# A change to a kernel

A Trainium2 kernel in raw Bass. Each change is traced through the code before it is run; then its result is given, and at the end why.

## The inputs

From the reference program:

~~~python
D_MODEL = 1024
BATCH = 1
SEQ = 512
DEPTH = 4
N_MIXERS = 3
N_NSA = (DEPTH + 2) // 3
N_SGU = (DEPTH + 1) // 3
N_POOL = DEPTH // 3
RMS_EPS = 1e-6
LN_EPS = 1e-5
NEG_INF = -1e30
FORCE_SCORE = 1e9
NSA_HEADS = 16
NSA_KV_GROUPS = 4
NSA_HPG = NSA_HEADS // NSA_KV_GROUPS
NSA_HEAD_DIM = D_MODEL // NSA_HEADS
CMP_BLOCK = 32
CMP_STRIDE = 16
CMP_HIDDEN = 4 * NSA_HEAD_DIM
SEL_BLOCK = 64
SEL_TOPN = 16
WINDOW = 512
NSA_QBLOCK = 64
NSA_IN = NSA_HEADS * NSA_HEAD_DIM + 6 * NSA_KV_GROUPS * NSA_HEAD_DIM + 3 * NSA_HEADS
ROPE_THETA = 500000.0
ROPE_DIM = NSA_HEAD_DIM // 4
SGU_GROUPS = 8
SGU_WIDTH = D_MODEL
SGU_GROUP_DIM = SGU_WIDTH // SGU_GROUPS
SGU_CHUNK = 128
POOL_WINDOWS = (2, 4, 8, 16)
POOL_GROUPS = len(POOL_WINDOWS)
POOL_WIDTH = D_MODEL
POOL_GROUP_DIM = POOL_WIDTH // POOL_GROUPS
FFN_HIDDEN = -(-8 * D_MODEL // (3 * 256)) * 256
kernel_name = 'hybrid_nsa_gmlp_pool_swiglu_trunk'
~~~

The reference program's inputs, by name, type and shape:

~~~text
x: float32 [1, 512, 1024]
positions: int32 [1, 512]
mix_norm: float32 [4, 1024]
ffn_norm: float32 [4, 1024]
final_norm: float32 [1024]
nsa_w_in: float32 [2, 1024, 2608]
nsa_cmp_pos_k: float32 [2, 32, 64]
nsa_cmp_k_w1: float32 [2, 2048, 256]
nsa_cmp_k_w2: float32 [2, 256, 64]
nsa_cmp_pos_v: float32 [2, 32, 64]
nsa_cmp_v_w1: float32 [2, 2048, 256]
nsa_cmp_v_w2: float32 [2, 256, 64]
nsa_w_out: float32 [2, 1024, 1024]
sgu_w_in: float32 [1, 1024, 2048]
sgu_ln_g: float32 [1, 1024]
sgu_ln_b: float32 [1, 1024]
sgu_w_s: float32 [1, 8, 128, 128]
sgu_b_s: float32 [1, 8, 128]
sgu_w_out: float32 [1, 1024, 1024]
pool_w_in: float32 [1, 1024, 1024]
pool_w_grp: float32 [1, 4, 256, 256]
pool_scale: float32 [1, 1024]
pool_w_out: float32 [1, 1024, 1024]
ffn_w_gate_up: float32 [4, 1024, 5632]
ffn_w_down: float32 [4, 2816, 1024]
~~~

## The kernel

This version passes the check below. Parts that the changes do not touch are left out, as marked.

~~~python
from contextlib import ExitStack
import numpy as np
import concourse.bass as bass
from concourse import mybir
F32 = mybir.dt.float32
F32R = mybir.dt.float32r
BF16 = mybir.dt.bfloat16
I32 = mybir.dt.int32
ALU = mybir.AluOpType
ACT = mybir.ActivationFunctionType
AX = mybir.AxisListType
P = 128
S = 512
D = 1024
MT = D // P
TT = S // P
HEADS, GROUPS, DH = 16, 4, 64
NCMP = 32
# ... lines 19 to 21 left out
RING = 4
# ... lines 23 to 26 left out
RMS_EPS, LN_EPS, NEG = 1e-6, 1e-5, -1e30
ROPE_THETA, ROPE_DIM = 500000.0, 16
# ... lines 29 to 31 left out
(KC, VC, KS, KWIN, W1K, W1V, W2, Q, GATE, V, NSA_OUT) = (0, 2, 4, 6, 8, 12, 16, 17, 25, 26, 30)
SGU_V, SGU_WS, SGU_U, SGU_OUT = 0, 8, 9, 17
POOL_Z, POOL_GRP, POOL_OUT = 0, 8, 10
TWO_PI = (6.28125, 0.0019340515136718750, 1.2556659146e-6)
# ... lines 36 to 41 stand in the diff
                  ("invf", 1), ("anyvalid", 1), ("corr", 4 * POOL_PAD)):
    PAR[_name] = _at
    _at += _n
PAR_COLS = _at
CON = {"ident": 0, "swap": 128, "causal": 256, "tril": 384, "cmask": 512, "end": 512 + TT * P}
# ... lines 47 to 61 left out
        self.norms = 2 * len(mixers) + 1
# ... lines 63 to 72 left out
VW = DH + 1
# ... lines 74 to 100 left out
def build(nc, x_in, positions, stream, params, consts, b_s, out, mixers=MIXERS):
    plan = Plan(mixers)
    ctx = ExitStack()
    with ctx:
        home = {}
        def sb(name, shape, dt):
            t = ctx.enter_context(nc.sbuf_tensor(name, shape, dt))
            home[name] = nc.sbuf_base - 4 * int(np.prod(shape[1:]))
            return t
        def over(name, shape, base, at):
            return nc.alloc_sbuf_tensor_at(name, shape, F32, offset=home[base] + 4 * at)
        def sem(name):
            return ctx.enter_context(nc.semaphore(name))
# ... lines 114 to 123 left out
        big = sb("big", [P, 2 * GROUPS * KCW], F32)
        tmp_all = sb("tmp", [P, TT * 2 * GROUPS * VW], F32)
        rstat = sb("rstat", [P, S + 2 * TT], F32)
        vstat = sb("vstat", [P, S + 2 * TT], F32)
        work = sb("work", [P, 2, S], F32)
        work2 = sb("work2", [P, 2, S], F32)
# ... lines 130 to 133 left out
        ident = sb("ident", [P, P], F32)
        tril = sb("tril", [P, P], BF16)
        ones = sb("ones", [P, P], F32R)
# ... lines 137 to 139 left out
        cmask_b = sb("cmask_b", [P, TT, P], BF16)
        kc_hi = sb("kc_hi", [P, P], F32R)
        kc_lo = sb("kc_lo", [P, P], F32R)
        gates = sb("gates", [P, TT, 3, HEADS], F32)
        nmax = sb("nmax", [P, 4, 4], F32)
# ... lines 145 to 150 stand in the diff
        vbd2 = over("vbd2", [P, 4 * VW], "sm_hi", S)
        vbd3 = over("vbd3", [P, 4 * VW], "sm_lo", S)
        bank = [ctx.enter_context(nc.psum_tensor(f"bank{i}", [P, S], F32)) for i in range(4)]
        pair = ctx.enter_context(nc.psum_tensor("bank45", [P, 2, S], F32))
        bank += [pair[:, 0, :], pair[:, 1, :]]
        bank += [ctx.enter_context(nc.psum_tensor(f"bank{i}", [P, S], F32)) for i in (6, 7)]
# ... lines 157 to 170 left out
        sq_hi = sm_hi[:, 0:2, :].rearrange("p a b -> p (a b)")
        sq_lo = sm_lo[:, 0:2, :].rearrange("p a b -> p (a b)")
# ... lines 173 to 176 left out
        bias_t = work[:, :, :].rearrange("p a b -> p (a b)")
# ... lines 178 to 183 stand in the diff
            return t[:, m, :] if type(m) is int else t[:, bass.ds(m, 1), :].rearrange("p o t -> p (o t)")
# ... lines 185 to 188 left out
        raw_full = [sem(f"raw_full{i}") for i in range(RAW)]
        par_full, con_full, pos_full, x_full, bs_full = (sem(n) for n in (
            "par_full", "con_full", "pos_full", "x_full", "bs_full"))
        out_done = sem("out_done")
        w_hi_ready, w_lo_ready = sem("w_hi_ready"), sem("w_lo_ready")
        block_done = sem("block_done")
# ... lines 195 to 203 stand in the diff
            "con_ready", "ones_ready", "rope_step", "rope_sin"))
        tab_ready = sem("tab_ready")
        rq_hi_ready, rq_lo_ready, swapped, rot_b, rotated = (sem(n) for n in (
            "rq_hi_ready", "rq_lo_ready", "swapped", "rot_b", "rotated"))
        kc_rows, key_hi_ready, key_lo_ready = sem("kc_rows"), sem("key_hi_ready"), sem("key_lo_ready")
        kc_pad = sem("kc_pad")
        cm_full, cm_hi_ready, cm_lo_ready = sem("cm_full"), sem("cm_hi_ready"), sem("cm_lo_ready")
        ch_full, ch_hi_ready = sem("ch_full"), sem("ch_hi_ready")
        kcmp_hi, vcmp_full = sem("kcmp_hi"), sem("vcmp_full")
        vbd_zero, vbd_ready, val_ones = sem("vbd_zero"), sem("vbd_ready"), sem("val_ones")
        gate_turned, gate_ready, gate_masked = sem("gate_turned"), sem("gate_ready"), sem("gate_masked")
        q_hi_ready, q_lo_ready = sem("q_hi_ready"), sem("q_lo_ready")
        score_ready, max_ready, cmax_ready, prob_ready = (sem(n) for n in (
            "score_ready", "max_ready", "cmax_ready", "prob_ready"))
        prob_t, pt_act, pt_dve, pv_done = sem("prob_t"), sem("pt_act"), sem("pt_dve"), sem("pv_done")
        den_step, cs_scaled, w_scaled, cs_added, osum_ready = (sem(n) for n in (
# ... lines 220 to 233 left out
        norm_of_mixer = lambda l: 2 * l
# ... lines 235 to 246 left out
        def wait_x(eng, n, m):
            if n == 0:
                eng.wait_ge(x_full, 16)
            else:
                eng.wait_ge(taken, plan.norm_blocks(n) + m + 1)
# ... lines 252 to 269 left out
            sp.wait_ge(out_done, 16 * MT)
# ... lines 271 to 287 stand in the diff
                    gp.wait_ge(kc_rows, 16 * a + 8 * (v + 1))
                    rows = bass.AP(tensor=big, offset=v * GROUPS * KCW + 2 * k0,
                                   ap=[[2 * GROUPS * KCW, P], [2, 4], [KCW, GROUPS], [16, NCMP]])
                    at = PAR["pos"] + 32 * plan.mixers[l][1] + 16 * v + k0
                    bias = bass.AP(tensor=par, offset=at, ap=[[PAR_COLS, P], [1, 4], [0, GROUPS], [0, NCMP]])
# ... lines 293 to 299 stand in the diff
                gp.memset(vbd3[:, :], 0.0).then_inc(vbd_zero, 1)
                gp.wait_ge(cm_lo_ready, 8 * (a + 1))
                gp.memset(vc_f[:, DH:VW], 1.0).then_inc(vbd_zero, 1)
                gp.wait_ge(vbd_zero, 4 * (a + 1))
                gp.wait_ge(vcmp_full, a + 1)
# ... lines 305 to 308 left out
            def attention(l, a):
                for i in range(ITEMS):
                    e = ITEMS * a + i
                    gp.wait_ge(cs_scaled, e + 1)
                    wait_past(gp, osum_t, e)
                    nc.gpsimd.tensor_tensor(osum, branch[:, 0, :], branch[:, 1, :], ALU.add).then_inc(cs_added, 1)
                    gp.wait_ge(w_scaled, e + 1)
                    gp.wait_ge(cs_added, e + 1)
# ... lines 317 to 327 left out
        def _(act):
            def split(b, slot=None):
# ... lines 330 to 332 left out
                act.wait_ge(raw_full[k], 16 * (nth + 1) if nth is not None else (b - k) * 8 + 16)
                if not (type(b) is int and b < RING):
                    act.wait_ge(block_done, b - RING + 1)
                nc.scalar.activation(w_hi[:, slot, :], raw[:, k, :], ACT.Copy).then_inc(w_hi_ready, 1)
            def split_after(b, slot):
                split(b + AHEAD, (slot + AHEAD) % RING)
# ... lines 339 to 350 stand in the diff
                with act.Fori(0, MT // RING) as i:
                    for k in range(RING):
                        split_after(i * RING + (b0 + k), (s0 + k) % RING)
                        xs_high(n, i * RING + k)
            def ffn(l):
                n = norm_of_ffn(l)
                def hidden_tile(t, b, slot, first=False):
# ... lines 358 to 363 stand in the diff
                    act.wait_ge(hid_full, t + 1)
                for p, tiles in enumerate(PARTS):
                    up, down = plan.part_block(l, p)
                    s0 = up % RING
                    t0 = HIDDEN_TILES * l + 8 * p
                    def pair(i):
                        for k in range(2):
                            hidden_tile(i * 2 + (t0 + k), i * 4 + (up + 2 * k), (s0 + 2 * k) % RING,
                                 p == 0 and k == 0 and type(i) is int)
                            nc.scalar.activation(hid_hi[:, bass.ds(i * 2 + k, 1), :], tmp[:, 3:4, :], ACT.Copy
# ... lines 374 to 380 stand in the diff
                        pair(i)
                    s0d = down % RING
                    with act.Fori(0, MT // RING) as i:
# ... lines 384 to 393 left out
            def nsa(l, a):
                B = plan.mix[l]
                n = norm_of_mixer(l)
                def post(j):
# ... lines 398 to 403 left out
                    for half in range(2):
                        g = 2 * (j % 2) + half
                        src = rt[64 * half:64 * half + 64, :]
                        if j < KS:
# ... lines 408 to 410 left out
                            nc.scalar.activation(kc2[0:64, v, g, 0:S], src, ACT.Copy).then_inc(kc_rows, 1)
                            nc.scalar.activation(kc2[64:128, v, g, 0:S - 1], src[:, 1:S], ACT.Copy
                                                 ).then_inc(kc_rows, 1)
                        else:
                            r = (j - KS) // 2
                            for h in (half, 1 - half):
                                nc.scalar.activation(key_hi[64 * h:64 * h + 64, r, g, :], src, ACT.Copy
                                                     ).then_inc(key_hi_ready, 1)
                def cm_high(c):
# ... lines 420 to 431 stand in the diff
                        post(j - 1)
# ... lines 433 to 479 left out
            def attention(l, a):
# ... lines 481 to 488 left out
                def exponents(p):
# ... lines 490 to 493 left out
                    else:
                        w = P * (t_of(i) + 1)
                        wait_past(act, prob_t, p0 + p - 3)
                        for j in range(n):
                            last = nc.scalar.activation(prob[:, p % 4, bass.ts(j, w)], bank[p % 2][:, bass.ts(j, w)],
                                                        ACT.Exp, bias=nmax[:, p % 4, j:j + 1])
                        last.then_inc(prob_ready, 1)
# ... lines 501 to 506 left out
                for s in range(STEPS):
# ... lines 508 to 513 left out
                            queries_high(a, i)
                    for i in items_at(s, LAST_W, OUT_T):
# ... lines 516 to 525 stand in the diff
                        split_after(b, b % RING)
                    if half == 0:
                        act.wait_ge(norm_step, 5 * (n + 1))
                    act.wait_ge(block_done, B + 4 * half + 4)
                    for t in range(TT):
                        src = bank[4 + t] if half else bank[(B + t) % RING]
                        nc.scalar.activation(sgu_v[:, t, bass.ts(half, S)], src[:, :],
                                             ACT.Gelu_apprx_tanh, scale=rcol[:, t, 0:1]).then_inc(v_gelu, 1)
                split_after(B + SGU_WS, (B + SGU_WS) % RING)
                act.wait_ge(ln_var, 1)
                nc.scalar.activation(lstd[:, 1, :], lstd[:, 0, :], ACT.Sqrt).then_inc(ln_std, 1)
                for m in range(MT):
# ... lines 538 to 540 left out
                    act.wait_ge(mix_full, m + 1)
                    nc.scalar.activation(mix_hi[:, m, :], tmp[:, 3, :], ACT.Copy).then_inc(mix_hi_ready, 1)
# ... lines 543 to 554 stand in the diff
                    if n % 4 == 0:
                        b = B + POOL_GRP + n // 4
# ... lines 557 to 569 left out
            nc.scalar.activation(ident[:, :], con[:, CON["ident"]:CON["ident"] + P], ACT.Copy).then_inc(con_ready, 1)
            nc.scalar.activation(tril[:, :], con[:, CON["tril"]:CON["tril"] + P], ACT.Copy).then_inc(con_ready, 1)
            nc.scalar.activation(swap[:, :], con[:, CON["swap"]:CON["swap"] + P], ACT.Copy).then_inc(con_ready, 1)
            nc.scalar.activation(ident_b[:, :], con[:, CON["ident"]:CON["ident"] + P], ACT.Copy
                                 ).then_inc(con_ready, 1)
            nc.scalar.activation(causal_b[:, :], con[:, CON["causal"]:CON["causal"] + P], ACT.Copy
                                 ).then_inc(con_ready, 1)
            nc.scalar.activation(cmask_b[:, :, :].rearrange("p a b -> p (a b)"),
                                 con[:, CON["cmask"]:CON["cmask"] + TT * P], ACT.Copy).then_inc(con_ready, 1)
            act.wait_ge(rope_step, ROPE_STEPS)
            nc.scalar.activation(rope[:, 1, :], tmp[:, 1, :], ACT.Sin).then_inc(rope_sin, 1)
            nc.scalar.activation(rope[:, 0, :], tmp[:, 2, :], ACT.Sin).then_inc(rope_sin, 1)
            a = 0
            for l, (kind, _) in enumerate(plan.mixers):
# ... lines 584 to 586 left out
                elif kind == "sgu":
                    sgu(l)
# ... lines 589 to 596 stand in the diff
                k = slot % RAW
                dve.wait_ge(w_hi_ready, b + 1)
                nc.vector.tensor_tensor(w_lo[:, slot, :], raw[:, k, :], f32(w_hi[:, slot, :]), ALU.subtract
# ... lines 600 to 602 left out
            def xs_low(n, m, at):
                dve.wait_ge(xs_hi_ready, at + 1)
# ... lines 605 to 613 stand in the diff
                nc.vector.tensor_tensor(t, y, y, ALU.mult).then_inc(sem_, 1)
                dve.wait_ge(sem_, base + 2)
                nc.vector.tensor_tensor(t, t, v, ALU.mult).then_inc(sem_, 1)
                dve.wait_ge(sem_, base + 3)
                nc.vector.tensor_scalar(t, t, -0.5, 1.5, ALU.mult, ALU.add).then_inc(sem_, 1)
                dve.wait_ge(sem_, base + 4)
                nc.vector.tensor_tensor(y, y, t, ALU.mult).then_inc(sem_, 1)
# ... lines 621 to 633 stand in the diff
            def out_projection(l):
                n, b0 = norm_of_ffn(l), plan.out_block(l)
                s0 = b0 % RING
                with dve.Fori(0, MT // RING) as i:
# ... lines 638 to 646 left out
            def ffn(l):
                n = norm_of_ffn(l)
                last = n + 1 == plan.norms - 1
                for p, tiles in enumerate(PARTS):
# ... lines 651 to 653 left out
                    def pair(i):
                        for k in range(2):
                            t, b, slot = i * 2 + (t0 + k), i * 4 + (up + 2 * k), (s0 + 2 * k) % RING
# ... lines 657 to 662 stand in the diff
                            split_after(b + 1, (slot + 1) % RING)
                            dve.wait_ge(block_done, b + 2)
                            nc.vector.tensor_tensor(tmp[:, 2, :], bank[(slot + 1) % RING][:, :], rrow, ALU.mult
# ... lines 666 to 673 left out
                            nc.vector.tensor_tensor(hid_lo[:, h, :], tmp[:, 3:4, :], f32(hid_hi[:, h, :]),
# ... lines 675 to 681 stand in the diff
                        pair(i)
                    s0d = down % RING
                    with dve.Fori(0, MT // RING) as i:
# ... lines 685 to 696 left out
            def nsa(l, a):
                B = plan.mix[l]
# ... lines 699 to 712 left out
                def finish(j):
# ... lines 714 to 731 left out
                    if j >= KS:
                        r = (j - KS) // 2
                        dve.wait_ge(rotated, rho + 1)
                        for half in range(2):
                            g = 2 * (j % 2) + half
                            src = rt[64 * half:64 * half + 64, :]
                            dve.wait_ge(key_hi_ready, 16 * a + 4 * (j - 4) + 2 * half + 1)
                            for h in (half, 1 - half):
                                nc.vector.tensor_tensor(key_lo[64 * h:64 * h + 64, r, g, :], src,
                                                        f32(key_hi[64 * half:64 * half + 64, r, g, :]),
                                                        ALU.subtract).then_inc(key_lo_ready, 1)
                def cm(c):
                    v = c // 4
                    dve.wait_ge(cm_full, 8 * a + c + 1)
                    dve.wait_ge(cm_hi_ready, 8 * a + c + 1)
# ... lines 747 to 753 stand in the diff
                    b, slot = B + j, (B + j) % RING
                    split_after(b, slot)
# ... lines 756 to 761 stand in the diff
                        dve.wait_ge(tab_ready, 2 * (a + 1))
# ... lines 763 to 898 left out
            def sgu(l):
                B, n = plan.mix[l], norm_of_mixer(l)
                def mask_weights():
                    b = B + SGU_WS
                    low = tril[:, :].unsqueeze(1).broadcast_to([P, 8, P])
                    dve.wait_ge(w_hi_ready, b + 1)
# ... lines 905 to 911 stand in the diff
                        if half == 0 and j == 2:
                            norm(n)
# ... lines 914 to 917 left out
                    for t in range(TT):
                        dve.wait_ge(v_gelu, 4 * half + t + 1)
                        nc.vector.bn_stats(bnst[:, t, half, :], sgu_v[:, t, bass.ts(half, S)]).then_inc(taken, 1)
# ... lines 921 to 925 left out
                nc.vector.tensor_scalar(lstd[:, 0, :], mv[:, :, 1], LN_EPS, None, ALU.add).then_inc(ln_var, 1)
                dve.wait_ge(ln_std, 1)
                rsqrt_steps(lstd[:, 0, :], lstd[:, 1, :], lstd[:, 2, :], ln_step, TT)
# ... lines 929 to 934 stand in the diff
                    nc.vector.scalar_tensor_tensor(
                        out=bias_t[:, bass.ts(g, P)], in0=bank[4 + g // 4][:, bass.ts(g % 4, P)],
                        scalar=col("ln_b", g), in1=bs_t[:, bass.ts(g, P)], op0=ALU.mult, op1=ALU.add
                    ).then_inc(bias_ready if g < 7 else taken, 1)
                for m in range(MT):
# ... lines 940 to 942 left out
                    nc.vector.tensor_tensor(tmp[:, 0, :], bank[b % RING][:, :], rrow, ALU.mult).then_inc(taken, 1)
                    dve.wait_ge(mixed, m + 1)
                    dve.wait_ge(taken, B + SGU_U)
                    nc.vector.scalar_tensor_tensor(
# ... lines 947 to 949 left out
                        op0=ALU.mult, op1=ALU.add).then_inc(sv_ready, 1)
                    dve.wait_ge(sv_ready, m + 1)
                    dve.wait_ge(u_gelu, m + 1)
                    nc.vector.tensor_tensor(tmp[:, 3, :], tmp[:, 1, :], tmp[:, 2, :], ALU.mult).then_inc(mix_full, 1)
                    dve.wait_ge(mix_full, m + 1)
                    dve.wait_ge(mix_hi_ready, m + 1)
                    nc.vector.tensor_tensor(mix_lo[:, m, :], tmp[:, 3, :], f32(mix_hi[:, m, :]), ALU.subtract
                                            ).then_inc(mix_lo_ready, 1)
                out_projection(l)
            def pool(l):
# ... lines 960 to 966 stand in the diff
                for z in range(MT):
                    b, m = B + z, MT - 1 - z
# ... lines 969 to 974 stand in the diff
                    nc.vector.tensor_tensor(bufs[0][:, POOL_PAD:], bank[b % RING][:, :], rrow, ALU.mult
# ... lines 976 to 988 left out
                    nc.vector.tensor_tensor(head, head, par[:, at:at + POOL_PAD], ALU.mult).then_inc(pool_step, 1)
# ... lines 990 to 1025 left out
            for i in range(3):
                angle_step(6 + i, nc.vector.scalar_tensor_tensor(out=ang, in0=turn, scalar=-TWO_PI[i], in1=ang,
                                                                 op0=ALU.mult, op1=ALU.add))
            angle_step(9, nc.vector.tensor_scalar(tmp[:, 1, :], ang, PI_F, -PI_F, ALU.min, ALU.max))
            angle_step(10, nc.vector.tensor_scalar(turn, ang, float(np.pi / 2), None, ALU.add))
            angle_step(11, nc.vector.tensor_scalar(aux, turn, float(np.pi), -2.0 * float(np.pi), ALU.is_gt,
# ... lines 1032 to 1039 stand in the diff
                    nsa(l, a)
                    a += 1
                elif kind == "sgu":
                    sgu(l)
                else:
# ... lines 1045 to 1052 stand in the diff
        @block.tensor
        def _(pe):
            def mm(out_, w, v, start, stop):
                return nc.tensor.matmul(out_, w, v, start=start, stop=stop)
# ... lines 1057 to 1066 left out
            def project(b, slot, nk, mov, ready=None, opened=False, before=None, order=None):
# ... lines 1068 to 1072 left out
                for k in order:
                    if before is not None:
                        before(k)
                    if ready is not None:
                        pe.wait_ge(ready[0], ready[1] + k + 1)
                    last = mm3(bank[slot][:, :], wslot(slot, k * P), mov(k), k == order[0], k == order[-1])
                last.then_inc(block_done, 1)
            xs = lambda k: (xs_hi[:, k, :], xs_lo[:, k, :])
# ... lines 1081 to 1095 stand in the diff
                for k in range(RING):
                    project(b0 + k, (s0 + k) % RING, MT, mix, ready if k == 0 else None,
                            before=before if k == 0 else None, order=order)
                with pe.Fori(1, MT // RING) as i:
                    for k in range(RING):
                        project(i * RING + (b0 + k), (s0 + k) % RING, MT, mix)
            def ffn(l):
                n = norm_of_ffn(l)
                for p, tiles in enumerate(PARTS):
# ... lines 1105 to 1108 left out
                    if p == 0:
                        project(up, s0, MT, xs, (xs_lo_ready, MT * n))
# ... lines 1111 to 1116 stand in the diff
                            project(i * RING + (up + k), (s0 + k) % RING, MT, xs)
                    s0d = down % RING
                    with pe.Fori(0, MT // RING) as i:
# ... lines 1120 to 1122 left out
            def swap_rows(rho):
                pe.wait_ge(rq_lo_ready, rho + 1)
                if not (type(rho) is int and rho == 0):
# ... lines 1126 to 1132 stand in the diff
                    return mm3(bank[banks[t]][:, :], x_t, wslot((b0 + j) % RING, kk * S, S), k == 0, k == 7)
                for j in range(4):
                    pe.wait_ge(w_lo_ready, b0 + j + 1)
                    if j == 0 and ready is not None:
                        pe.wait_ge(xs_lo_ready, ready + 2)
                        for t in range(TT):
                            pe.wait_ge(taken, b0 - RING + t + 1)
                            for kk in range(2):
                                last = part(j, kk, t)
                    else:
                        for kk in range(2):
                            if ready is not None:
                                pe.wait_ge(xs_lo_ready, ready + 2 * j + kk + 1)
# ... lines 1146 to 1153 stand in the diff
                for j in range(W1K):
# ... lines 1155 to 1162 stand in the diff
                for j in range(W1K, W2):
                    b, slot = B + j, (B + j) % RING
                    v, half = (j - W1K) // 4, j % 2
                    open_block(b)
                    dst = bank[slot if not half else (slot - 1) % RING][:, 0:P]
                    for k in range(8):
# ... lines 1169 to 1171 left out
                        last = mm3(dst, wslot(slot, k * P), (cm_hi[:, v, bass.ts(kt, P)], cm_lo[:, v, bass.ts(kt, P)]),
                                   kt == 0, kt == 15)
                    last.then_inc(block_done, 1)
# ... lines 1175 to 1179 left out
                for q in range(2):
                    last = mm3(bank[6][:, 0:DH], (ch_hi[:, 2 + q, :], ch_lo[:, 2 + q, :]),
                               wslot(slot, 2 * P + q * DH, DH), q == 0, q == 1)
                last.then_inc(block_done, 1)
# ... lines 1184 to 1190 left out
                def turn_gates():
                    pe.wait_ge(taken, B + V)
                    for t in range(TT):
                        last = nc.tensor.transpose(bank[(B + V) % RING][:, bass.ts(t, P)],
# ... lines 1195 to 1201 stand in the diff
                pe.wait_ge(gate_ready, TT * (a + 1))
# ... lines 1203 to 1205 left out
                def scores(p):
# ... lines 1207 to 1210 left out
                    if first == 0:
                        pe.wait_ge(q_lo_ready, 2 * (i0 + i + 1))
                        mm(dst[:, 0:P], ident_b[:, :], cmask_b[:, t, :], True, False)
                        for j in range(4):
                            q = q_home[g][:, j, bass.ts(t, P)]
                            mm(dst[:, bass.ts(j, NCMP)], q, kc_hi[:, bass.ts(g, NCMP)], False, False)
                            last = mm(dst[:, bass.ts(j, NCMP)], q, kc_lo[:, bass.ts(g, NCMP)], False, j == 3)
                    else:
                        w = P * (t + 1)
                        for k in range(n):
# ... lines 1221 to 1224 left out
                            last = mm(dst[:, bass.ts(k * (t + 1) + t, P)], ident_b[:, :], causal_b[:, :], False, True)
                    last.then_inc(score_ready, 1)
                def turn(p):
                    pe.wait_ge(prob_ready, p0 + p + 1)
                    wait_copied(pe, a, p - 2)
                    for k in range(pack_width(p) // P):
                        last = nc.tensor.transpose(bank[2 + p % 2][:, bass.ts(k, P)], prob[:, p % 4, bass.ts(k, P)],
                                                   ident[:, :])
                    last.then_inc(prob_t, 1)
                def products(p):
# ... lines 1235 to 1237 left out
                    if first == 0:
# ... lines 1239 to 1242 left out
                        last = mm(bank[4][:, 0:4 * VW], pt[:, p % 4, 0:P], vbd[g], True, True)
                    else:
                        if first == 5:
                            wait_past(pe, w_scaled, i0 + i)
                        for k in range(n):
                            br, j = (first + k - 1) // 4, (first + k - 1) % 4
                            for kb in range(t + 1):
                                last = mm(bank[5 + br][:, bass.ts(j, VW)], pt[:, p % 4, bass.ts(k * (t + 1) + kb, P)],
                                          val[:, kb, g + GROUPS * br, :], kb == 0, kb == t)
                    last.then_inc(pv_done, 1)
                def turn_out(i):
                    pe.wait_ge(osum_ready, i0 + i + 1)
                    wait_past(pe, o_lo_ready, i0 + i)
                    for m in range(2):
                        last = nc.tensor.transpose(bank[7][:, bass.ts(m, P)], osum[:, bass.ts(m, P)], ident[:, :])
# ... lines 1258 to 1273 left out
                        pe.wait_ge(o_lo_ready, i0 + ITEMS)
# ... lines 1275 to 1282 stand in the diff
                    if m < RING:
# ... lines 1284 to 1287 left out
                def mixing(q):
# ... lines 1289 to 1293 left out
                    for t in range(TT):
                        last = mm(bank[6 + q % 2][:, bass.ts(t, P)], sgu_v[:, t, bass.ts(q, P)],
                                  ws[:, bass.ts(q, P)], True, True)
                    last.then_inc(mixed, 1)
# ... lines 1298 to 1300 left out
                for h in range(2):
                    last = mm(bank[4 + h][:, :], f32(ones[:, :]), ws[:, bass.ts(h, S)], True, True)
                last.then_inc(row_sums, 1)
# ... lines 1304 to 1310 left out
            def pool(l):
                B = plan.mix[l]
                n0 = norm_of_mixer(l)
                for z in range(MT):
# ... lines 1315 to 1320 stand in the diff
                    if n % 4 == 0:
# ... lines 1322 to 1324 left out
                    for c in range(2):
                        k = 2 * (m // 2) + c
                        pe.wait_ge(d_lo, MT - k)
                        last = mm3(dst[:, :], wslot(b % RING, (2 * q + c) * P), hid(k), c == 0, c == 1)
                    last.then_inc(grp_done if n % 4 < 3 else block_done, 1)
# ... lines 1330 to 1333 left out
            for l, (kind, _) in enumerate(plan.mixers):
# ... lines 1335 to 1339 left out
                else:
# ... lines 1341 to 1346 stand in the diff
    return _pad(b)
# ... lines 1348 to 1351 left out
def _stream(i, mixers, total):
    out = []
    for l, (kind, j) in enumerate(mixers):
# ... lines 1355 to 1380 left out
        both = np.stack([gate, lin], axis=1)
# ... lines 1382 to 1389 left out
def _params(i):
# ... lines 1391 to 1406 left out
    half = ROPE_DIM // 2
# ... lines 1408 to 1415 left out
def _consts():
# ... lines 1417 to 1419 left out
    half = ROPE_DIM // 2
# ... lines 1421 to 1431 left out
def kernel(mixers=MIXERS, **inputs):
# ... lines 1433 to 1435 left out
    plan = Plan(mixers)
# ... lines 1437 to 1452 left out
~~~

## The check

Each version is built for the chip and then run in the instruction-level simulator with its race detector on. The run must end, and the outputs must be finite and agree with the reference within bounds. A version can fail by a data race, a semaphore race, a deadlock, NaN or inf, wrong values, a read of memory that it has not written, or a refusal by the build. The simulator fills memory that was never written with NaN and refuses most reads of bytes that still belong to an earlier tile. The race detector takes semaphore waits and drains, with what follows from them, as order. Queue order serves between TensorE's matmuls and transposes, except in the row-tile case below; on another engine it does not order a compute instruction's write after an earlier compute instruction's read, whatever the distance. It also counts as data races, when nothing orders them, two engines on one PSUM bank and 32-partition quadrant, reads included; two matmuls from different row tiles of one tiling mode into one bank and quadrant; and two Pool instructions in which different Q7 cores both read or both write the same 16 partitions, the cores being counted from each operand's start partition. A wait on an engine's compute instruction covers its earlier compute instructions. Most reads of SBUF or PSUM bytes last written under another tensor's name are refused, padding included.

## Change 1, to the kernel above

~~~diff
--- before.py
+++ after.py
@@ -36,6 +36,7 @@
 ROUND = 1.5 * 2.0 ** 23
 PI_F = 3.1415925
 ROPE_STEPS = 13
+SQUARES = 2 * MT - 2
 PAR = {}
 _at = 0
 for _name, _n in (("gn", 9 * MT), ("ln_g", MT), ("ln_b", MT), ("pool_scale", MT), ("pos", 2 * 2 * 16),
@@ -145,6 +146,7 @@
         rden = sb("rden", [P, 3, 4], F32)
         bnst = sb("bnst", [P, TT, 2, 6], F32)
         mv = sb("mv", [P, TT, 2], F32)
+        ncols = sb("ncols", [P, 2, 2 * TT], F32)
         lstd = sb("lstd", [P, 4, TT], F32)
         attn = over("attn", [P, MT, S], "xs_lo", 0)
         branch = over("branch", [P, 4, 4 * DH], "xs_hi", 4 * S)
@@ -178,6 +180,8 @@
         bs_t = work2[:, :, :].rearrange("p a b -> p (a b)")
         con = big[:, 0:CON_COLS]
         rrow, rcol = rstat[:, 0:S], rstat[:, S:S + 2 * TT].rearrange("p (t c) -> p t c", c=2)
+        rstd, vcol, ncol = rstat[:, S:S + 2 * TT], ncols[:, 0, :], ncols[:, 1, :]
+        diag = vstat[:, 0:S].rearrange("p (t q) -> p t q", t=TT)
         def f32(ap):
             return ap.bitcast(F32)
         def tile(t, m):
@@ -195,9 +199,9 @@
         taken = sem("taken")
         xs_hi_ready, xs_lo_ready = sem("xs_hi_ready"), sem("xs_lo_ready")
         sq_step = sem("sq_step")
-        sq_hi_ready, sq_lo_ready = sem("sq_hi_ready"), sem("sq_lo_ready")
         norm_sum, var_ready, std_ready, norm_step = (sem(n) for n in (
             "norm_sum", "var_ready", "std_ready", "norm_step"))
+        diag_ready, row_sum, row_ready = sem("diag_ready"), sem("row_sum"), sem("row_ready")
         silu_ready, hid_full = sem("silu_ready"), sem("hid_full")
         hid_hi_ready, hid_lo_ready = sem("hid_hi_ready"), sem("hid_lo_ready")
         con_ready, ones_ready, rope_step, rope_sin = (sem(n) for n in (
@@ -271,17 +275,20 @@
         @block.gpsimd
         def _(gp):
             def squares(n):
-                base = (2 * MT - 1) * n
+                base = SQUARES * n
                 wait_x(gp, n, 0)
                 if n:
-                    gp.wait_ge(norm_step, 5 * n)
+                    gp.wait_ge(norm_sum, n)
                 gp.tensor_tensor(work[:, 0, :], x[:, 0, :], x[:, 0, :], ALU.mult).then_inc(sq_step, 1)
-                with gp.Fori(1, MT) as m:
+                with gp.Fori(1, MT - 1) as m:
                     wait_x(gp, n, m)
                     gp.wait_ge(sq_step, 2 * m + base - 1)
                     gp.tensor_tensor(work2[:, 0, :], tile(x, m), tile(x, m), ALU.mult).then_inc(sq_step, 1)
                     gp.wait_ge(sq_step, 2 * m + base)
                     gp.tensor_tensor(work[:, 0, :], work[:, 0, :], work2[:, 0, :], ALU.add).then_inc(sq_step, 1)
+                wait_x(gp, n, MT - 1)
+                gp.wait_ge(sq_step, base + SQUARES - 1)
+                gp.tensor_tensor(work2[:, 0, :], x[:, MT - 1, :], x[:, MT - 1, :], ALU.mult).then_inc(sq_step, 1)
             def nsa(l, a):
                 for c in range(8):
                     v, k0 = c // 4, 4 * (c % 4)
@@ -293,7 +300,7 @@
                     wait_past(gp, cm_lo_ready, 8 * a + c)
                     nc.gpsimd.tensor_tensor(tmp[:, 3, :].rearrange("p (k g n) -> p k g n", k=4, g=GROUPS), rows,
                                             bias, ALU.add).then_inc(cm_full, 1)
-                gp.wait_ge(norm_step, 5 * (norm_of_mixer(l) + 1))
+                gp.wait_ge(row_sum, norm_of_mixer(l) + 1)
                 gp.memset(vstat[:, :], 0.0).then_inc(vbd_zero, 1)
                 gp.wait_ge(block_done, plan.mix[l] + W2 + 1)
                 gp.memset(vbd2[:, :], 0.0).then_inc(vbd_zero, 1)
@@ -339,12 +346,12 @@
             def xs_high(n, m):
                 wait_x(act, n, m)
                 nc.scalar.activation(tile(xs_hi, m), tile(x, m), ACT.Copy, scale=g_of(n, m)).then_inc(xs_hi_ready, 1)
-            def sum_split(n):
-                act.wait_ge(sq_step, (2 * MT - 1) * (n + 1))
-                nc.scalar.activation(sq_hi, work[:, 0, :], ACT.Copy).then_inc(sq_hi_ready, 1)
             def root(n):
-                act.wait_ge(var_ready, 2 * (n + 1))
-                nc.scalar.activation(rstat[:, :], vstat[:, :], ACT.Sqrt).then_inc(std_ready, 1)
+                act.wait_ge(var_ready, n + 1)
+                nc.scalar.activation(rstd, vcol, ACT.Sqrt).then_inc(std_ready, 1)
+            def row(n):
+                act.wait_ge(row_sum, n + 1)
+                nc.scalar.activation(rrow, bank[4][:, :], ACT.Copy).then_inc(row_ready, 1)
             def out_projection(l):
                 n, b0 = norm_of_ffn(l), plan.out_block(l)
                 s0 = b0 % RING
@@ -358,6 +365,7 @@
                     split_after(b, slot)
                     if first:
                         root(n)
+                        row(n)
                     act.wait_ge(taken, b + 1)
                     nc.scalar.activation(tmp[:, 1, :], tmp[:, 0, :], ACT.Silu).then_inc(silu_ready, 1)
                     split_after(b + 1, (slot + 1) % RING)
@@ -374,7 +382,6 @@
                                                  ).then_inc(hid_hi_ready, 1)
                     first = 0
                     if p == 0:
-                        sum_split(n)
                         pair(0)
                         first = 1
                     with act.Fori(first, tiles // 2) as i:
@@ -420,12 +427,12 @@
                     act.wait_ge(cm_full, 8 * a + c + 1)
                     nc.scalar.activation(cm_hi[:, c // 4, bass.ts(c % 4, S)], tmp[:, 3, :], ACT.Copy
                                          ).then_inc(cm_hi_ready, 1)
-                sum_split(n)
                 for j in range(W1K):
                     b, slot = B + j, (B + j) % RING
                     split_after(b, slot)
                     if j == 0:
                         root(n)
+                        row(n)
                     if j not in (VC, VC + 1):
                         rope_high(b, slot, 14 * a + (j if j < 2 else j - 2))
                     if j:
@@ -516,10 +523,11 @@
                         out_high(i)
             def sgu(l):
                 B, n = plan.mix[l], norm_of_mixer(l)
-                sum_split(n)
                 for half in range(2):
                     for j in range(4):
                         b = B + 4 * half + j
+                        if half == 0 and j == 3:
+                            row(n)
                         if half == 0 and j == 2:
                             root(n)
                             act.dma_start(bs_t, b_s.partition_broadcast(P)).then_inc(bs_full, 16)
@@ -543,12 +551,12 @@
                 out_projection(l)
             def pool(l):
                 B = plan.mix[l]
-                sum_split(norm_of_mixer(l))
                 for z in range(MT):
                     m = MT - 1 - z
                     split_after(B + z, (B + z) % RING)
                     if z == 0:
                         root(norm_of_mixer(l))
+                        row(norm_of_mixer(l))
                     act.wait_ge(d_full, z + 1)
                     nc.scalar.activation(hid_hi[:, m, :], tmp[:, 3, :], ACT.Copy).then_inc(d_hi, 1)
                 for n in range(MT):
@@ -589,8 +597,8 @@
                 else:
                     pool(l)
                 ffn(l)
-            sum_split(plan.norms - 1)
             root(plan.norms - 1)
+            row(plan.norms - 1)
         @block.vector
         def _(dve):
             def split(b, slot):
@@ -605,9 +613,6 @@
                 nc.vector.scalar_tensor_tensor(out=tile(xs_lo, m), in0=tile(x, m), scalar=g_of(n, m),
                                                in1=f32(tile(xs_hi, m)), op0=ALU.mult, op1=ALU.subtract
                                                ).then_inc(xs_lo_ready, 1)
-            def sum_split(n):
-                dve.wait_ge(sq_hi_ready, n + 1)
-                nc.vector.tensor_tensor(sq_lo, work[:, 0, :], f32(sq_hi), ALU.subtract).then_inc(sq_lo_ready, 1)
             def rsqrt_steps(v, y, t, sem_, base):
                 nc.vector.reciprocal(y, y).then_inc(sem_, 1)
                 dve.wait_ge(sem_, base + 1)
@@ -621,13 +626,14 @@
                 dve.wait_ge(sem_, base + 5)
             def norm(n):
                 dve.wait_ge(norm_sum, n + 1)
-                nc.vector.tensor_scalar(vstat[:, 0:S], bank[4][:, :], 1.0 / D, RMS_EPS, ALU.mult, ALU.add
+                nc.vector.tensor_scalar(vcol, bank[5][:, 0:2 * TT], 1.0 / D, RMS_EPS, ALU.mult, ALU.add
                                         ).then_inc(var_ready, 1)
-                nc.vector.tensor_scalar(vstat[:, S:S + 2 * TT], bank[5][:, 0:2 * TT], 1.0 / D, RMS_EPS, ALU.mult,
-                                        ALU.add).then_inc(var_ready, 1)
                 dve.wait_ge(std_ready, n + 1)
-                both = work[:, :, :].rearrange("p a b -> p (a b)")[:, 0:S + 2 * TT]
-                rsqrt_steps(vstat[:, :], rstat[:, :], both, norm_step, 5 * n)
+                rsqrt_steps(vcol, rstd, ncol, norm_step, 5 * n)
+                if n == 0:
+                    dve.wait_ge(con_ready, 6)
+                nc.vector.tensor_tensor(diag, ident[:, :].unsqueeze(1).broadcast_to([P, TT, P]),
+                                        rcol[:, :, 0:1].broadcast_to([P, TT, P]), ALU.mult).then_inc(diag_ready, 1)
             def add_residual(m, b, slot):
                 dve.wait_ge(block_done, b + 1)
                 nc.vector.tensor_tensor(tile(x, m), bank[slot][:, :], tile(x, m), ALU.add).then_inc(taken, 1)
@@ -657,6 +663,7 @@
                             split_after(b, slot)
                             if p == 0 and k == 0 and type(i) is int:
                                 norm(n)
+                                dve.wait_ge(row_ready, n + 1)
                             dve.wait_ge(block_done, b + 1)
                             nc.vector.tensor_tensor(tmp[:, 0, :], bank[slot][:, :], rrow, ALU.mult
                                                     ).then_inc(taken, 1)
@@ -675,7 +682,6 @@
                                                     ALU.subtract).then_inc(hid_lo_ready, 1)
                     first = 0
                     if p == 0:
-                        sum_split(n)
                         pair(0)
                         first = 1
                     with dve.Fori(first, tiles // 2) as i:
@@ -747,7 +753,6 @@
                     nc.vector.tensor_tensor(cm_lo[:, v, bass.ts(c % 4, S)], tmp[:, 3, :],
                                             f32(cm_hi[:, v, bass.ts(c % 4, S)]), ALU.subtract
                                             ).then_inc(cm_lo_ready, 1)
-                sum_split(n)
                 for v in range(2):
                     nc.vector.memset(kc2[:, v, :, S - 1:KCW], 0.0).then_inc(kc_pad, 1)
                 for j in range(W1K):
@@ -756,6 +761,7 @@
                     if j == 0:
                         norm(n)
                         dve.wait_ge(rope_sin, 2)
+                        dve.wait_ge(row_ready, n + 1)
                         for i in range(2):
                             nc.vector.tensor_tensor(work[:, i, :], rope[:, i, :], rrow, ALU.mult
                                                     ).then_inc(tab_ready, 1)
@@ -905,7 +911,6 @@
                     nc.vector.tensor_tensor(ws[:, :].rearrange("p (g t) -> p g t", g=8),
                                             raw[:, b % RAW, :].rearrange("p (g t) -> p g t", g=8), low, ALU.mult
                                             ).then_inc(w_lo_ready, 1)
-                sum_split(n)
                 for half in range(2):
                     for j in range(4):
                         b = B + 4 * half + j
@@ -929,6 +934,7 @@
                 for t in range(TT):
                     nc.vector.tensor_scalar(sgu_v[:, t, :], sgu_v[:, t, :], mv[:, t, 0:1], lstd[:, 1, t:t + 1],
                                             ALU.subtract, ALU.mult).then_inc(vn_ready, 1)
+                dve.wait_ge(row_ready, n + 1)
                 dve.wait_ge(row_sums, 1)
                 dve.wait_ge(bs_full, 16)
                 for g in range(8):
@@ -960,7 +966,6 @@
                 B = plan.mix[l]
                 width = POOL_PAD + S
                 bufs = [big[:, i * width:(i + 1) * width] for i in range(3)]
-                sum_split(norm_of_mixer(l))
                 for buf in bufs:
                     nc.vector.memset(buf[:, 0:POOL_PAD], 0.0).then_inc(z_pad, 1)
                 steps = 0
@@ -969,6 +974,7 @@
                     split_after(b, b % RING)
                     if z == 0:
                         norm(norm_of_mixer(l))
+                        dve.wait_ge(row_ready, norm_of_mixer(l) + 1)
                         dve.wait_ge(z_pad, 3)
                     gi = m // 2
                     dve.wait_ge(block_done, b + 1)
@@ -1032,8 +1038,6 @@
                                                    ALU.mult))
             angle_step(12, nc.vector.tensor_tensor(turn, turn, aux, ALU.add))
             angle_step(13, nc.vector.tensor_scalar(turn, turn, PI_F, -PI_F, ALU.min, ALU.max))
-            dve.wait_ge(con_ready, 6)
-            dve.wait_ge(rope_sin, 2)
             a = 0
             for l, (kind, _) in enumerate(plan.mixers):
                 if kind == "nsa":
@@ -1045,8 +1049,8 @@
                     pool(l)
                 ffn(l)
             n = plan.norms - 1
-            sum_split(n)
             norm(n)
+            dve.wait_ge(row_ready, n + 1)
             for m in range(MT):
                 nc.vector.scalar_tensor_tensor(out=qf[:, m, :], in0=x[:, m, :], scalar=g_of(n, m), in1=rrow,
                                                op0=ALU.mult, op1=ALU.mult).then_inc(y_out, 1)
@@ -1081,15 +1085,18 @@
             hid = lambda k: (hid_hi[:, k, :], hid_lo[:, k, :])
             mix = lambda k: (mix_hi[:, k, :], mix_lo[:, k, :])
             def norm(n):
-                pe.wait_ge(sq_lo_ready, n + 1)
+                pe.wait_ge(sq_step, SQUARES * (n + 1))
                 if n == 0:
                     pe.wait_ge(ones_ready, 1)
-                mm(bank[4][:, :], ones[:, :], sq_hi, True, False)
-                mm(bank[4][:, :], ones[:, :], sq_lo, False, True)
                 for t in range(TT):
-                    mm(bank[5][:, 2 * t:2 * t + 2], sq_hi[:, bass.ts(t, P)], ones[:, 0:2], True, False)
-                    last = mm(bank[5][:, 2 * t:2 * t + 2], sq_lo[:, bass.ts(t, P)], ones[:, 0:2], False, True)
+                    for sq in (work, work2):
+                        last = mm(bank[5][:, 2 * t:2 * t + 2], sq[:, 0, bass.ts(t, P)], f32(ones[:, 0:2]),
+                                  sq is work, sq is work2)
                 last.then_inc(norm_sum, 1)
+            def norm_row(n):
+                pe.wait_ge(diag_ready, n + 1)
+                mm(bank[4][:, :], f32(ones[:, :]), diag.rearrange("p t q -> p (t q)"), True, True
+                   ).then_inc(row_sum, 1)
             def out_projection(l, ready=None, before=None, order=range(MT)):
                 b0 = plan.out_block(l)
                 s0 = b0 % RING
@@ -1111,6 +1118,8 @@
                         norm(n)
                         for k in range(1, RING):
                             project(up + k, (s0 + k) % RING, MT, xs)
+                            if k == 1:
+                                norm_row(n)
                         first = 1
                     with pe.Fori(first, tiles // 2) as i:
                         for k in range(RING):
@@ -1126,7 +1135,7 @@
                     pe.wait_ge(rot_b, rho)
                 mm(bank[5][:, :], swap[:, :], sq_hi, True, False)
                 mm(bank[5][:, :], swap[:, :], sq_lo, False, True).then_inc(swapped, 1)
-            def values(b0, banks, amid=None, ready=None, spare=0):
+            def values(b0, banks, amid={}, ready=None, spare=0):
                 def part(j, kk, t):
                     k = 2 * j + kk
                     x_t = (xs_hi[:, k, bass.ts(t, P)], xs_lo[:, k, bass.ts(t, P)])
@@ -1146,8 +1155,8 @@
                             for t in range(TT):
                                 last = part(j, kk, t)
                     last.then_inc(block_done, 1 + spare * (j == 3))
-                    if j == 1 and amid is not None:
-                        amid()
+                    if j in amid:
+                        amid[j]()
             def nsa(l, a):
                 B = plan.mix[l]
                 n = norm_of_mixer(l)
@@ -1155,8 +1164,8 @@
                     project(B + j, (B + j) % RING, MT, xs, (xs_lo_ready, MT * n) if j == 0 else None)
                     if j == 0:
                         norm(n)
-                        if a == 0:
-                            pe.wait_ge(con_ready, 6)
+                    if j == 1:
+                        norm_row(n)
                     if j and j - 1 not in (VC, VC + 1):
                         swap_rows(14 * a + (j - 1 if j - 1 < 2 else j - 3))
                 swap_rows(14 * a + 5)
@@ -1195,7 +1204,7 @@
                                                    work2[:, 0, bass.ts(t, P)], ident[:, :])
                     last.then_inc(gate_turned, 1)
                 pe.wait_ge(rot_b, 14 * (a + 1))
-                values(B + V, range(4, 8), turn_gates)
+                values(B + V, range(4, 8), {1: turn_gates})
                 out_projection(l, before=attention(l, a))
             def attention(l, a):
                 p0, i0 = NPACKS * a, ITEMS * a
@@ -1275,8 +1284,9 @@
                 return last_out
             def sgu(l):
                 B, n = plan.mix[l], norm_of_mixer(l)
-                values(B, [(B + t) % RING for t in range(TT)], lambda: norm(n), MT * n)
-                pe.wait_ge(var_ready, 2 * (n + 1))
+                values(B, [(B + t) % RING for t in range(TT)], {1: lambda: norm(n), 2: lambda: norm_row(n)}, MT * n)
+                pe.wait_ge(var_ready, n + 1)
+                pe.wait_ge(row_ready, n + 1)
                 values(B + 4, range(4, 8), spare=1)
                 def unit(m):
                     b = B + SGU_U + m
@@ -1315,6 +1325,8 @@
                     project(B + z, (B + z) % RING, MT, xs, (xs_lo_ready, MT * n0) if z == 0 else None)
                     if z == 0:
                         norm(n0)
+                    if z == 1:
+                        norm_row(n0)
                 for n in range(MT):
                     m, dst = grouped(l, n)
                     b, q = B + POOL_GRP + n // 4, m % 4
@@ -1341,6 +1353,7 @@
                     pool(l)
                 ffn(l)
             norm(plan.norms - 1)
+            norm_row(plan.norms - 1)
 def _tiles(w, nk=MT):
     K, M = w.shape
     b = w.reshape(K // P, P, M // P, P).transpose(2, 1, 0, 3).reshape(M // P, P, (K // P) * P)
~~~

### Trace

1. Hunks in order.
- `SQUARES = 2 * MT - 2` = 14.
- New SBUF tensor `ncols`, [128, 2, 8] F32, 64 bytes per partition.
- Views: `rstd` on rstat 512:520, `vcol` and `ncol` on ncols, `diag` on vstat 0:512.
- Semaphores `sq_hi_ready` and `sq_lo_ready` go; `diag_ready`, `row_sum`, `row_ready` come.
- Pool `squares`: the last square stays in work2; the first wait becomes `norm_sum`.
- Pool memset of vstat waits `row_sum`.
- ACT: `sum_split` goes, `root` covers 8 columns, `row` copies bank 4 to rrow; calls added in ffn, nsa, sgu, pool and the end.
- DVE: `sum_split` goes, `norm` covers 8 columns and then builds diag; `row_ready` waits are added; in nsa the `sum_split(n)` before the kc2 memsets goes; the prologue waits `con_ready, 6` and `rope_sin, 2` go.
- PE: `norm` sums work and work2 into bank 5, `norm_row` fills bank 4; `values` takes a dict; the nsa wait on `con_ready` goes.

2. Squares count. The first multiply makes base+1. `Fori(1, MT - 1)` runs m = 1..6 with two increments each. At m=1 it waits base+1, writes work2, waits base+2, adds: base+3. At m=4 it waits base+7 and base+8, reaching base+9. At m=6 it waits base+11 and base+12, reaching base+13. The tail waits `base + SQUARES - 1` = base+13, so the last add has finished reading work2, and it makes base+14. PE waits `SQUARES * (n + 1)`. The counts agree.

3. Can the next squares overwrite work or work2 while PE sums them? `gp.wait_ge(norm_sum, n)` needs the last matmul of norm n-1, and PE's matmuls complete in order. DVE's uses of work (rope tables, bias) precede the residual `taken` that `wait_x` demands. Does the sgu DMA into `bs_t` (work2) hit PE's read? ACT issues it after `root(n)`, which waited `var_ready, n + 1`, raised after DVE waited `norm_sum, n + 1`. That line orders them.

4. Operands of the new matmuls. `sq[:, 0, bass.ts(t, P)]` is a [128,128] stationary F32, `f32(ones[:, 0:2])` a [128,2] moving F32, so out is [128,2] in bank 5. Pairs are opened and closed before the next start, so clearing bits does no harm to finished columns, whose data remain. `norm_row` multiplies ones by diag: for each token column q of block t only partition q is nonzero, holding 1/rms, so every output row gets rrow. N = 512 is one bank. The diag operands are both [128,4,128], SBUF, starting at partition 0. The values are right.

5. DVE norm chain. vcol is read from bank 5, `var_ready` reaches n+1, ACT takes the root, and `rsqrt_steps(..., 5 * n)` ends with `wait_ge(sem_, base + 5)`. Diag therefore reads a finished rstd. ncol is written as t before it is read. At n=0 ident needs `con_ready, 6`, and ACT makes exactly six such increments: ident, tril, swap, ident_b, causal_b, cmask_b.

6. Bank 4 and rrow. ACT `row` waits `row_sum`; DVE touches bank 5 only in norm. The old rrow readers on DVE are before diag on the same engine, and `diag_ready` to `row_sum` covers them. In sgu, `values(B + 4, range(4, 8))` comes after waits on `var_ready` and `row_ready`, so banks 4 and 5 are free. The Pool memset of vstat follows `row_sum`, when PE has read diag.

7. Deadlock? In ffn, PE does `project(up)`, `norm`, `project(up+1)`, `norm_row`. DVE calls `split_after(b, slot)` before norm, so block up+1 is split by then if AHEAD is at least 1 (its line is left out). ACT likewise splits before root and row. In sgu, DVE's norm is at j=2 and PE's norm is after block j=1; ACT's `row` at j=3 needs PE's j=2 block, already split. In pool and nsa the row follows block 1. No cycle shows.

8. Removed PE wait: `if a == 0: pe.wait_ge(con_ready, 6)`. The first `swap_rows` comes at j=1 after `norm_row(n)`, which waits `diag_ready, 1`, raised by DVE after its own `con_ready, 6`. Swap is covered.

9. Removed DVE prologue waits. Which DVE instructions now come before norm(0)? `con = big[:, 0:CON_COLS]` holds the constants that ACT copies: tril at 384:512, cmask at 512:1024. In layer 0, an nsa layer (N_NSA = 2 with DEPTH 4, the a=0 branch), DVE runs `for v in range(2): nc.vector.memset(kc2[:, v, :, S - 1:KCW], 0.0)` before the loop over j. Is kc2 the same memory as big? Its definition is left out, but Pool reads the same rows through `bass.AP(tensor=big, offset=v * GROUPS * KCW + 2 * k0, ...)` after `kc_rows`, and big is [P, 2*GROUPS*KCW], so kc2 is big viewed as (v, g, KCW).

10. The bytes. With v=0, g=0 the memset covers columns 511 up to KCW-1. Pool's largest row index is 24 + 6 + 16*31 = 526, so KCW is at least 527. Columns 511..526 lie in tril (511) and cmask (512 on). ACT reads them in `activation(tril[:, :], con[:, CON["tril"]:...])` and in the cmask_b copy.

11. What orders memset after those reads? Before the change there were three lines: `dve.wait_ge(con_ready, 6)`, `dve.wait_ge(rope_sin, 2)`, and in nsa `sum_split(n)` with its wait on `sq_hi_ready`, which ACT raised after its copies. All three are gone from before the memset. The replacements, `con_ready, 6` inside `norm` and `rope_sin, 2`, sit at j=0, after the memset in program order. The angle steps are DVE work that ACT waits for through `rope_step`; that points from DVE to ACT. A prologue weight split would wait only on `w_hi_ready`. Any such ACT splits for DVE's prologue sit in the left-out lines in front of the constant copies and would not cover them. Lines 699 to 712 are left out and stand among the nsa definitions; no printed line there supplies an order.

12. Consequence. DVE's memset is unordered with ACT's constant reads. Even if time happens to put it later, because 13 dependent angle steps run first, the detector works by waits. If it came early, tril or cmask would be damaged.

13. Remaining places. `values(..., {1: turn_gates})` matches `if j in amid`. The final `norm` and `norm_row` mirror root and row. rope's Sin reads of tmp are protected by the `rope_sin` wait kept at j=0, ahead of later tmp writes on the printed path.

14. Weighing. Arithmetic, counts and banks hold. The one fault found is the padding memset of kc2 over con, with no wait left between it and ACT's reads; it is met in the first layer on every schedule as an unordered pair. The forecast is a data race on big, resting on the absence of a covering wait in the left-out lines.

Verdict before the run: it fails with a data race (chance of passing: 10 in 100).

### Result

The version failed with a data race.

~~~text
RaceCondition: Single-core race (core 0)
WRITE(big) without proper synchronization with prior op READ(big) which is Activation instruction #13, but this WRITE is only synchronized with Activation instructions through #11.
Prior Instruction I-705 : ACT Activation out=[dt.bfloat16@tril_set:[[128, 128], [1, 128]]] in=[dt.float32@big_set+384:[[4224, 128], [1, 128]], 0, 1, 0] func=ActivationFunctionType.Copy  update:S[con_ready]++1
Current Instruction I-4616 : DVE Memset wait:S[rope_step]>=13 out=[dt.float32@big_set+511:[[4224, 128], [528, 4], [1, 17]]] mode=Const constant=0  update:S[kc_pad]++1
~~~

## Trying a fix

Steps 9 to 12 found it. The READ is ACT's tril copy, I-705, instruction #13, from `big` column 384; the WRITE is DVE memset I-4616 from column 511, ordered only through #11. Restoring the removed prologue `con_ready` wait covers every copy, and also `pool`'s padding memset.

~~~diff
--- before.py
+++ after.py
@@ -1039,4 +1039,5 @@
             angle_step(12, nc.vector.tensor_tensor(turn, turn, aux, ALU.add))
             angle_step(13, nc.vector.tensor_scalar(turn, turn, PI_F, -PI_F, ALU.min, ALU.max))
+            dve.wait_ge(con_ready, 6)
             a = 0
             for l, (kind, _) in enumerate(plan.mixers):
~~~

The sixth `con_ready` increment is on the cmask copy, the last reader of `con`, so the wait orders every ACT copy before the memset. No count or space changes, and ACT makes the six increments before it waits for `rope_step`, so no cycle arises. The remaining risk is a second race that this early stop hid, since the removed `sum_split` waits also ordered DVE, ACT and PE elsewhere; the printed chains through `norm_sum`, `std_ready` and `row_sum` seem to replace them. Chance of passing: 80 in 100.

The patched version passed the check.

The run confirms the cause and that the one restored wait closes the race, with no further fault behind it that the check finds; the patched version was not run on a chip. The patch cures the fault and keeps the change. It gives up DVE starting its first layer before all six constant copies are done, and makes the `if n == 0` wait in `norm` redundant. A wait just before the `kc2` memsets would also serve this layer order, though not a `pool` layer placed first.

## Why change 1 failed

The rule is the check's: two engines on the same SBUF bytes, at least one of them writing, need waits that order them, directly or through other engines. DVE's `rope_step` waits are on its own work. Before the change, the prologue waits and the `sq_hi_ready` wait in `sum_split(n)` stood before the memset. The Trainium skill's architecture overview calls unsynchronised access to the same memory a real hazard: if ACT ran late, a chip could zero tril or cmask columns (not run).

The trace in hindsight. The forecast was right, by the right cause. Steps 9 to 11 decided it, and they hold. Step 6 is false in "DVE touches bank 5 only in norm": the sgu bias reads `bank[4 + g // 4]`, which is bank 5 for g = 4 to 7. The fault found does not rest on that. Step 9 inferred that `kc2` is `big`, and step 10 that KCW is at least 527, since the definitions are left out; the message settles both, with KCW 528. Step 11 rested on left-out lines for the absence of another wait, and the message confirms it. Step 7 assumed AHEAD is at least 1, also left out; the patched version has the same order and ran to its end. Step 13 kept `rope_sin` at `j == 0`, and the patched version passes with it there.

To carry over. When a change removes or moves a wait, list every later access that the wait ordered, on that engine or through it, up to the place where another wait covers the same work. Check each against the accesses to the bytes it shares under any name, here the padding memset over constants that ACT may still be copying.
